# A change to a kernel

A Trainium2 kernel in Tile for eight cores. Each change is traced through the code before it is run; then its result is given, and at the end why.

## The inputs

From the reference program:

~~~python
D_MODEL = 1024
BATCH = 1
SEQ = 256
DEPTH = 1
DEC_BATCH = 1
DEC_SEQ = 2048
PAST_LEN = 128
D_MIX = D_MODEL
N_MIXERS = 4
D_BRANCH = D_MIX // N_MIXERS
N_GROUPS = 4
D_GROUP = D_BRANCH // N_GROUPS
POOL_WINDOWS = (2, 4, 8, 16)
CHUNK = 128
GRID_W = 64
NA_KH_MAX = 8
NA_KW = 16
N_IN_SLICES = 11
D_IN = N_IN_SLICES * D_BRANCH
RMS_EPS = 1e-6
LN_EPS = 1e-5
kernel_name = "hybrid_parallel_group_encoder"
_first_inputs = setup_float32
_narrow_inputs = setup_float32
_drawn_inputs = setup_float32
def setup_float32(seed: int = 0) -> dict:
    key = jax.random.key(0)
    ks = jax.random.split(key, 17)
    f32 = jnp.float32
    n = lambda k, s: jax.random.normal(k, s, f32)
    return {
        "x_prompt": n(ks[0], (BATCH, SEQ, D_MODEL)),
        "x_sample": n(ks[1], (DEC_BATCH, DEC_SEQ, D_MODEL)),
        "c_prompt": n(ks[2], (BATCH, D_MODEL)),
        "c_sample": n(ks[3], (DEC_BATCH, D_MODEL)),
        "norm_g": 1.0 + 0.02 * n(ks[4], (DEPTH, D_MODEL)),
        "w_ada": n(ks[5], (DEPTH, D_MODEL, 3 * D_MODEL)) * (0.5 * D_MODEL ** -0.5),
        "b_ada": 0.02 * n(ks[6], (DEPTH, 3 * D_MODEL)),
        "w_in": n(ks[7], (DEPTH, D_MODEL, D_IN)) * D_MODEL ** -0.5,
        "w_out": n(ks[8], (DEPTH, D_MIX, D_MODEL)) * D_MIX ** -0.5,
        "pool_w": n(ks[9], (DEPTH, N_GROUPS, D_GROUP, D_GROUP)) * D_GROUP ** -0.5,
        "pool_scale": 1.0 + 0.02 * n(ks[10], (DEPTH, D_BRANCH)),
        "sgu_norm_g": 1.0 + 0.02 * n(ks[11], (DEPTH, D_BRANCH)),
        "sgu_w": n(ks[12], (DEPTH, N_GROUPS, CHUNK, CHUNK)) * CHUNK ** -0.5,
        "sgu_b": 1.0 + 0.02 * n(ks[13], (DEPTH, N_GROUPS, CHUNK)),
        "fnet_w": n(ks[14], (DEPTH, N_GROUPS, D_GROUP, D_GROUP)) * D_GROUP ** -0.5,
        "na_rpb": 0.1 * n(ks[15], (DEPTH, N_GROUPS, 2 * NA_KH_MAX - 1, 2 * NA_KW - 1)),
        "final_norm_g": 1.0 + 0.02 * n(ks[16], (D_MODEL,)),
    }
def setup_float32(seed=0):
    import zlib
    import numpy as np
    out = dict(_first_inputs(seed))
    spreads = {}
    factors = {'norm_g': 8.0,
     'b_ada': 4.513,
     'pool_scale': 8.0,
     'sgu_norm_g': 8.0,
     'sgu_b': 8.0,
     'na_rpb': 8.0,
     'final_norm_g': 2.864}
    for name, (base, spread) in spreads.items():
        noise = np.random.default_rng([zlib.crc32(name.encode()), seed]).standard_normal(out[name].shape)
        drawn = base * np.exp(spread * noise) if base else spread * noise
        out[name] = __import__('jax').numpy.asarray(drawn.astype(out[name].dtype))
    for name, factor in factors.items():
        out[name] = (out[name] * factor).astype(out[name].dtype)
    return out
def setup_float32(seed=0):
    out = dict(_narrow_inputs(seed))
    wider = {'pool_scale': 4.62,
     'sgu_norm_g': 6.08,
     'sgu_b': 6.27,
     'na_rpb': 7.51,
     'final_norm_g': 3.37}
    for name, times in wider.items():
        mean = out[name].mean()
        out[name] = (mean + times * (out[name] - mean)).astype(out[name].dtype)
    return out
def setup_float32(seed=0):
    import zlib
    import numpy as np
    out = dict(_drawn_inputs(seed))
    spreads = {}
    factors = {}
    for name, (base, spread) in spreads.items():
        noise = np.random.default_rng([zlib.crc32(name.encode()), seed]).standard_normal(out[name].shape)
        drawn = base * np.exp(spread * noise) if base else spread * noise
        out[name] = __import__('jax').numpy.asarray(drawn.astype(out[name].dtype))
    for name, factor in factors.items():
        out[name] = (out[name] * factor).astype(out[name].dtype)
    return out
def setup_inputs():
    return {k: jnp.asarray(v).astype(jnp.bfloat16) for k, v in setup_float32(0).items()}
~~~

## The kernel

This version passes the check below.

~~~python
import numpy as np
import ml_dtypes
from concourse import mybir
import concourse.bass as bass
from concourse.libnrt import PhysicalAddress, get_dma_mask_from_physical, logical_to_physical_core_id
BF = mybir.dt.bfloat16
F32 = mybir.dt.float32
AF = mybir.ActivationFunctionType
ALU = mybir.AluOpType
AX = ("core_a", "core_b", "hbm")
G8 = [list(range(8))]
NEG = -1.0e30
def input_shard_spec():
    return {"w_ada": (None, None, AX), "b_ada": (None, AX)}
def _bf(a):
    return np.ascontiguousarray(np.asarray(a, dtype=np.float64).astype(np.float32)).astype(ml_dtypes.bfloat16)
def _tables():
    t = {}
    t["ident"] = _bf(np.eye(128))
    p = np.arange(128)[:, None, None]
    lt = np.arange(8)[None, :, None]
    l = lt * 128 + p
    par, m = np.meshgrid(np.arange(2), np.arange(128), indexing="ij")
    ct = np.zeros((8, 128, 8, 2, 256))
    for i in range(8):
        k = (256 * i + 2 * m + par).reshape(-1)[None, None, :]
        ang = 2 * np.pi * ((l * k) % 2048) / 2048
        ct[i, :, :, 0] = np.cos(ang)
        ct[i, :, :, 1] = np.sin(ang)
    t["dft"] = _bf(ct)
    pt = np.zeros((8, 128, 2, 2, 32))
    l2 = np.arange(2)[None, :, None] * 128 + np.arange(128)[:, None, None]
    for i in range(8):
        k = (32 * i + np.arange(32))[None, None, :]
        ang = 2 * np.pi * ((l2 * k) % 256) / 256
        pt[i, :, :, 0] = np.cos(ang)
        pt[i, :, :, 1] = np.sin(ang)
    c = np.arange(64)
    C = np.cos(2 * np.pi * np.outer(c, c) / 64)
    Sn = -np.sin(2 * np.pi * np.outer(c, c) / 64)
    bd = np.zeros((128, 2, 128))
    for h in range(2):
        bd[64 * h:64 * h + 64, 0, 64 * h:64 * h + 64] = C
        bd[64 * h:64 * h + 64, 1, 64 * h:64 * h + 64] = Sn
    hm = np.ones((8, 128, 32))
    hm[0, :, 0:8] = 0
    hm[7, :, 8:16] = 0
    hm[0, :, 16:24] = 0
    hm[7, :, 24:32] = 0
    ic = np.zeros((8, 128, 2, 288))
    for i in range(8):
        for g, w in enumerate((2, 4, 8, 16)):
            for L, n, o in ((2048, 256, 0), (256, 32, 256)):
                tt = n * i + np.arange(n)
                lo = np.clip(tt - w // 2, 0, L)
                hi = np.clip(tt - w // 2 + w, 0, L)
                ic[i, 64 * (g % 2):64 * (g % 2) + 64, g // 2, o:o + n] = 1.0 / (hi - lo)
    cm = np.zeros((128, 2, 40))
    for half in range(2):
        cc = 32 * half + 31 - np.arange(32)
        cst = np.clip(cc - 8, 0, 48)
        kc = np.arange(64)
        ok = (kc[None] >= cst[:, None]) & (kc[None] < cst[:, None] + 16)
        mm = np.where(ok, 0.0, NEG)
        cm[:, half] = np.tile(mm[:, (0 if half == 0 else 24):(40 if half == 0 else 64)], (4, 1))
    sel = np.zeros((8, 128, 4))
    sel[:, :, 1] = 1
    sel[:, :, 3] = 1
    sel[0, :, 0], sel[0, :, 1] = 1, 0
    sel[7, :, 2], sel[7, :, 3] = 1, 0
    rep = lambda a: np.broadcast_to(a.reshape(1, 128, -1), (8, 128, a.size // 128))
    t["blob"] = _bf(np.concatenate([hm, sel, rep(cm), rep(bd), ic.reshape(8, 128, -1), pt.reshape(8, 128, -1)], axis=2))
    return t
def kernel(tc, ins, outs):
    nc = tc.nc
    T = {k: nc.inline_tensor(v, name="tab_" + k) for k, v in _tables().items()}
    POOLE = [mybir.EngineType.Pool]
    def popc(m):
        return bin(m).count("1")
    def phys(arm, rank):
        base = arm.logical - arm.logical % 8
        return PhysicalAddress.from_phys(
            logical_to_physical_core_id(base + rank, arm.pa.node_id, trn_type="TRN2"), arm.pa.node_id)
    def send(cc, arm, d, dst, src, sem, local=None):
        t = phys(arm, d)
        m = get_dma_mask_from_physical(arm.pa.phys, t.phys)
        cc.remote_dma(dst, src, remote_sem=sem, pid=t.pnc, routing_id=t.rid, dma_engine_mask=m, local_sem=local)
        return popc(m)
    def expect(arm, plan):
        r = arm.logical % 8
        return sum(popc(get_dma_mask_from_physical(phys(arm, s).phys, arm.pa.phys))
                   for s in range(8) for e in plan(s) if e[0] == r)
    import contextlib
    es = contextlib.ExitStack()
    with es:
        es.enter_context(tc.manual_schedule())
        sb = es.enter_context(tc.sbuf_pool(name="sb", bufs=1))
        wk = es.enter_context(tc.sbuf_pool(name="wk", bufs=2))
        ps = es.enter_context(tc.psum_pool(name="ps", bufs=8))
        def S(name, shape, dt=BF):
            return sb.tile(shape, dt, name=name)
        def P(shape, dt=F32, name="pb"):
            return ps.tile(shape, dt, name=name, tag="bank")
        xe = S("xe", [128, 2, 8, 256])
        wada = xe[:].rearrange("p a b c -> p (a b c)")[:, 0:3072].rearrange("p (k c) -> p k c", k=8)
        cvec = S("cvec", [128, 2, 8])
        xt = S("xt", [128, 3, 1024])
        bada = S("bada", [1, 384])
        wsrc = ins["w_ada"][0].rearrange("(p k) c -> p k c", k=8)
        ident = S("ident", [128, 128])
        rows = S("rows", [12, 128])
        ones = S("ones", [1, 2])
        ssq = S("ssq", [128, 3], F32)
        mhalf = S("mhalf", [128, 1], F32)
        zz = S("zz", [1, 128])
        dmy = S("dmy", [1, 2])
        cth = S("cth", [128, 2, 8])
        csil = S("csil", [128, 2, 8])
        bdw = S("bdw", [128, 2, 2, 128])
        qbd = S("qbd", [128, 2, 9, 4, 32])
        pbias = S("pbias", [128, 4, 64])
        pbufs = [S("pb%d" % i, [128, 8, 64]) for i in range(4)]
        for tl, v in [(ones, 1.0), (mhalf, -0.5), (ssq, 1.0), (zz, 0.0), (qbd, 0.0), (bdw, 0.0), (pbias, NEG)] + [(pb, 0.0) for pb in pbufs]:
            nc.vector.memset(tl[:], v)
        nc.sync.dma_start(out=ident[:], in_=T["ident"][:, :])
        for h in range(2):
            nc.sync.dma_start(out=wada[:, 4 * h:4 * h + 4], in_=wsrc[:, 4 * h:4 * h + 4])
        nc.gpsimd.dma_start(out=cvec[:, 0, :], in_=ins["c_sample"][0].rearrange("(p k) -> p k", k=8))
        nc.gpsimd.dma_start(out=cvec[:, 1, :], in_=ins["c_prompt"][0].rearrange("(p k) -> p k", k=8))
        pidA = nc.scalar.partition_id()
        for t in range(2):
            nc.scalar.dma_start(out=xt[:, t, :], in_=ins["x_sample"][0, bass.ds(pidA * 256 + 128 * t, 128), :])
        nc.scalar.dma_start(out=xt[0:32, 2, :], in_=ins["x_prompt"][0, bass.ds(pidA * 32, 32), :])
        nc.scalar.dma_start(out=xt[32:40, 2, :], in_=ins["x_prompt"][0, bass.ds((pidA * 32 + 248) % 256, 8), :])
        pidP = nc.gpsimd.partition_id()
        nc.gpsimd.dma_start(out=xt[40:48, 2, :], in_=ins["x_prompt"][0, bass.ds((pidP * 32 + 32) % 256, 8), :])
        nc.gpsimd.dma_start(out=xt[48:56, 2, :], in_=ins["x_sample"][0, bass.ds((pidP * 256 + 2040) % 2048, 8), :])
        nc.gpsimd.dma_start(out=xt[56:64, 2, :], in_=ins["x_sample"][0, bass.ds((pidP * 256 + 256) % 2048, 8), :])
        nc.scalar.activation(out=dmy[:], in_=ones[:], func=AF.Gelu_apprx_tanh)
        nc.scalar.activation(out=cth[:], in_=cvec[:], func=AF.Tanh, scale=0.5)
        nc.vector.scalar_tensor_tensor(out=csil[:], in0=cth[:], scalar=1.0, in1=cvec[:], op0=ALU.add, op1=ALU.mult)
        nc.vector.tensor_scalar(out=csil[:], in0=csil[:], scalar1=0.5, scalar2=None, op0=ALU.mult)
        nc.sync.dma_start(out=bada[:], in_=ins["b_ada"][:, :])
        nc.sync.dma_start(out=rows[0:8], in_=ins["norm_g"][0].rearrange("(k p) -> k p", p=128))
        winb = S("winb", [128, 4, 8, 256])
        A_IN, A_G, B_U, B_V, B_G, C_IN, C_G, D_Q, D_K, D_V, D_G = range(11)
        ORDER = (D_V, D_K, C_IN, B_V, D_Q, A_IN, B_U, D_G, B_G, A_G, C_G)
        win = {s: winb[:, i % 4] for i, s in enumerate(ORDER)}
        def load_win(s):
            nc.sync.dma_start(out=win[s], in_=ins["w_in"][0][:, s * 256:(s + 1) * 256].rearrange("(k p) c -> p k c", p=128))
        load_win(D_V)
        nc.sync.dma_start(out=rows[8:10], in_=ins["pool_scale"][0].rearrange("(k p) -> k p", p=128))
        nc.sync.dma_start(out=rows[10:12], in_=ins["sgu_norm_g"][0].rearrange("(k p) -> k p", p=128))
        scr = nc.dram_tensor("rpb_scr", [1, 2048], BF)
        nc.gpsimd.dma_start(out=scr[0:1, 64:1924], in_=ins["na_rpb"].rearrange("o h a b -> o (h a b)"))
        pad = scr[0:1, 0:1]
        nc.gpsimd.dma_start(out=bass.AP(tensor=pad.tensor, offset=pad.offset, ap=[[2048, 1], [1924, 2], [1, 64]]), in_=zz[0:1, :].rearrange("o (a b) -> o a b", a=2))
        blob = S("blob", [128, 1076])
        pidS = nc.sync.partition_id()
        nc.sync.dma_start(out=blob[:], in_=T["blob"][bass.ds(pidS, 1)].rearrange("o p c -> (o p) c"))
        hmask = blob[:, 0:32]
        cmask = blob[:, 36:116].rearrange("p (h c) -> p h c", h=2)
        cs64 = blob[:, 116:372].rearrange("p (f c) -> p f c", f=2)
        icnt = blob[:, 372:948].rearrange("p (a c) -> p a c", a=2)
        dftp = blob[:, 948:1076].rearrange("p (l f c) -> p l f c", l=2, f=2)
        sel = S("sel", [128, 4], F32)
        btab = S("btab", [128, 2, 15, 40])
        rtab = S("rtab", [128, 15, 48])
        mod_s = S("mod_s", [128, 3, 2], F32)
        modl = S("modl", [128, 8, 6], F32)
        landx = S("landx", [128, 8, 512])
        vE = S("vE", [128, 6, 256])
        kT = [S("kT%d" % ct, [128, 12, 64]) for ct in range(2)]
        landkp = S("landkp", [128, 8, 64])
        landpp = S("landpp", [128, 2, 768])
        kp = S("kp", [128, 2, 32])
        gx = S("gx", [128, 2, 256])
        pp = S("pp", [32, 3, 256])
        halo = [ap for tl in (kT[0], kT[1]) for ap in (tl[:, 0:4, :], tl[:, 8:12, :])] + [vE[:, 0:2, :], vE[:, 4:6, :]]
        def plan_m(r):
            return [((r + j) % 8, modl[:, r, :], mod_s[:].rearrange("p t i -> p (t i)")) for j in range(8)]
        def plan_kv(r):
            out = []
            for d in range(8):
                prv = d - 1 if d else 1
                nxt = d + 1 if d < 7 else 6
                for src_rank, s0 in ((prv, 0), (nxt, 8)):
                    if src_rank == r:
                        for ct in range(2):
                            out.append((d, kT[ct][:, s0:s0 + 4, :], kT[ct][:, 4:8, :]))
                        out.append((d, vE[:, s0 // 2:s0 // 2 + 2, :], vE[:, 2:4, :]))
            for j in range(8):
                out.append(((r + j) % 8, landkp[:, r, :], kp[:].rearrange("p a b -> p (a b)")))
            return out
        def plan_x(r):
            return [((r + j) % 8, landx[:, r, :], gx[:].rearrange("p t c -> p (t c)")) for j in range(8)]
        def plan_p(r):
            return [((r + j) % 8, landpp[32 * (r % 4):32 * (r % 4) + 32, r // 4, :], pp[:].rearrange("p a b -> p (a b)")) for j in range(8)]
        ces = es.enter_context(contextlib.ExitStack())
        coll = ces.enter_context(tc.collective(replica_groups=G8, shared_outs=[modl[:], landx[:], landkp[:], landpp[:]] + halo, sems=5))
        def exchange(plan, sem, acq):
            for arm in tc.SwitchCoreId(POOLE, n=128):
                r = arm.logical % 8
                sent[arm.logical] = sent.get(arm.logical, 0) + sum(send(coll, arm, d, dst, src, sem, coll.sems[4]) for d, dst, src in plan(r))
                coll.wait_inc(sem, expect(arm, plan), acquire=acq)
        mps = P([128, 3, 2])
        for t in range(3):
            for k in range(8):
                nc.tensor.matmul(mps[:, t, :], wada[:, k, t * 128:(t + 1) * 128], csil[:, :, k], start=(k == 0), stop=False)
            nc.tensor.matmul(mps[:, t, :], bada[0:1, t * 128:(t + 1) * 128], ones[:], start=False, stop=True)
        junk = S("junk", [128, 1024])
        junk2 = S("junk2", [128, 1024])
        rstd = S("rstd", [128, 3], F32)
        xn = S("xn", [128, 3, 1024])
        NTOK = (128, 128, 64)
        cps = P([128, 16], BF)
        nc.tensor.transpose(cps[:, 0:8], rows[0:8], ident[0:8, 0:8])
        cols = S("cols", [128, 16], F32)
        def f_rstd(a, b):
            nc.vector.tensor_scalar(out=rstd[:, a:b], in0=ssq[:, a:b], scalar1=1.0 / 1024, scalar2=1e-6, op0=ALU.mult, op1=ALU.add)
            nc.gpsimd.tensor_tensor(out=rstd[:, a:b], in0=rstd[:, a:b], in1=mhalf[:].broadcast_to([128, b - a]), op=ALU.pow)
        def f_xn(t):
            n = NTOK[t]
            nc.vector.tensor_scalar(out=xn[0:n, t], in0=xt[0:n, t], scalar1=rstd[0:n, t:t + 1], scalar2=None, op0=ALU.mult)
        nc.scalar.activation(out=junk[:], in_=xt[:, 1], func=AF.Square, accum_out=ssq[:, 1:2])
        nc.vector.tensor_tensor_reduce(out=junk2[:], in0=xt[:, 0], in1=xt[:, 0], scale=1.0, scalar=0.0, op0=ALU.mult, op1=ALU.add, accum_out=ssq[:, 0:1])
        nc.scalar.activation(out=junk[0:64], in_=xt[0:64, 2], func=AF.Square, accum_out=ssq[0:64, 2:3])
        f_rstd(0, 1)
        nc.vector.tensor_copy(out=mod_s[:], in_=mps[:])
        for s in ORDER[1:4]:
            nc.vector.tensor_copy(out=win[s][0:1, 0, 0:1], in_=mod_s[0:1, 2, 0:1])
            load_win(s)
        sent = {}
        exchange(plan_m, coll.sems[0], [modl[:]])
        modv = modl[:].rearrange("p r (t i) -> p (r t) i", i=2)
        tpA = [P([128, 4, 256], BF), P([128, 4, 256], BF)]
        tpB = P([128, 8, 64], BF)
        f_xn(0)
        nc.vector.tensor_copy(out=cols[:, 0:8], in_=cps[:, 0:8])
        f_rstd(1, 3)
        f_xn(1)
        f_xn(2)
        for t in range(3):
            n = NTOK[t]
            for k in range(8):
                dst = tpA[k // 4][:, k % 4, t * 128:(t + 1) * 128] if t < 2 else tpB[:, k, :]
                nc.tensor.transpose(dst, xn[0:n, t, k * 128:(k + 1) * 128], ident[0:n, 0:n])
        for h in range(4):
            src = scr[0:1, 0:1]
            src = bass.AP(tensor=src.tensor, offset=src.offset + 64 - 24 + 465 * h, ap=[[1, 32], [31, 15], [1, 48]])
            nc.scalar.dma_start(out=rtab[32 * h:32 * h + 32], in_=src)
        amul = S("amul", [128, 8, 2], F32)
        nc.vector.scalar_tensor_tensor(out=amul[:], in0=modv[:, 8:16, :], scalar=1.0,
                                       in1=cols[:, 0:8].rearrange("p (k o) -> p k o", o=1).broadcast_to([128, 8, 2]),
                                       op0=ALU.add, op1=ALU.mult)
        hT = S("hT", [128, 8, 320])
        sguw = S("sguw", [128, 4, 128])
        nc.sync.dma_start(out=sguw[:], in_=ins["sgu_w"][0].rearrange("h p q -> p h q"))
        for which, nm in ((0, "pool_w"), (1, "fnet_w")):
            for h in range(2):
                nc.sync.dma_start(out=bdw[64 * h:64 * h + 64, which, :, 64 * h:64 * h + 64],
                                  in_=ins[nm][0].rearrange("(ct h) c d -> h c ct d", h=2)[h])
        bB = S("bB", [128, 2, 128])
        for h in range(2):
            srcb = ins["sgu_b"][0, h:h + 1, :]
            nc.sync.dma_start(out=bB[64 * h:64 * h + 64], in_=bass.AP(tensor=srcb.tensor, offset=srcb.offset, ap=[[0, 64], [256, 2], [1, 128]]))
        for k in range(8):
            src = tpA[k // 4][:, k % 4, :]
            if k < 4:
                nc.vector.tensor_scalar(out=hT[:, k, 0:256], in0=src, scalar1=amul[:, k, 0:1], scalar2=modv[:, k, 0:1], op0=ALU.mult, op1=ALU.add)
            else:
                nc.scalar.activation(out=hT[:, k, 0:256], in_=src, func=AF.Identity, scale=amul[:, k, 0:1], bias=modv[:, k, 0:1])
        for lo, hi, idx in ((256, 304, 1), (304, 320, 0)):
            n = hi - lo
            nc.vector.tensor_tensor(out=hT[:, :, lo:hi], in0=tpB[:, :, lo - 256:hi - 256], in1=amul[:, :, idx:idx + 1].broadcast_to([128, 8, n]), op=ALU.mult)
            nc.vector.tensor_tensor(out=hT[:, :, lo:hi], in0=hT[:, :, lo:hi], in1=modv[:, 0:8, idx:idx + 1].broadcast_to([128, 8, n]), op=ALU.add)
        gb = S("gb", [128, 8, 2])
        nc.vector.tensor_scalar(out=gb[:], in0=modv[:, 16:24, :], scalar1=0.5, scalar2=None, op0=ALU.mult)
        for half in range(2):
            nc.gpsimd.tensor_tensor(out=btab[:, half], in0=rtab[:, :, 8 - 8 * half:48 - 8 * half], in1=cmask[:, half:half + 1, :].broadcast_to([128, 15, 40]), op=ALU.add)
        bias = S("bias", [128, 4, 2, 8, 40])
        for a in range(4):
            nc.gpsimd.tensor_copy(out=bias[:, a], in_=btab[:, :, 3:11, :])
        nc.gpsimd.tensor_copy(out=pbias[:, :, bass.ds((pidP % 2) * 24, 40)], in_=btab[:, bass.ds(pidP % 2, 1), bass.ds(7 - pidP // 2, 4), :].rearrange("p o r c -> p (o r) c"))
        def proj_ch(s, ct, n=288):
            p_ = P([128, 512])
            for k in range(8):
                nc.tensor.matmul(p_[:, 0:n], win[s][:, k, ct * 128:(ct + 1) * 128], hT[:, k, 0:n], start=(k == 0), stop=(k == 7))
            return p_
        def proj_tok(s, t):
            p_ = P([128, 512])
            for k in range(8):
                nc.tensor.matmul(p_[:, 0:256], hT[:, k, t * 128:t * 128 + 128], win[s][:, k, :], start=(k == 0), stop=(k == 7))
            return p_
        prm = P([128, 3, 2, 32])
        def proj_prm(i, s):
            for ct in range(2):
                for k in range(8):
                    nc.tensor.matmul(prm[:, i, ct, :], win[s][:, k, ct * 128:(ct + 1) * 128], hT[:, k, 256:288], start=(k == 0), stop=(k == 7))
        for t in range(2):
            p_ = proj_tok(D_V, t)
            nc.scalar.copy(out=vE[:, 2 + t, :], in_=p_[:, 0:256])
        proj_prm(1, D_V)
        load_win(D_Q)
        for ct in range(2):
            p_ = proj_ch(D_K, ct)
            nc.scalar.copy(out=kT[ct][:, 4:8, :].rearrange("p s c -> p (s c)"), in_=p_[:, 0:256])
            nc.vector.tensor_copy(out=kp[:, ct, :], in_=p_[:, 256:288])
        exchange(plan_kv, coll.sems[1], halo + [landkp[:]])
        load_win(A_IN)
        gBt = S("gBt", [128, 1024])
        gB = gBt[:]
        for hf in range(2):
            gps = P([128, 512])
            for k in range(4):
                nc.tensor.matmul(gps[:, k * 128:(k + 1) * 128], gb[:, 4 * hf + k, 0:1].broadcast_to([128, 128]), ident[:], start=True, stop=True)
            nc.scalar.copy(out=gB[:, hf * 512:(hf + 1) * 512], in_=gps[:])
        wout = S("wout", [128, 8, 1024])
        dft = S("dft", [128, 8, 2, 256])
        fng = S("fng", [128, 1024])
        dsrc = T["dft"][bass.ds(pidS, 1)].rearrange("o p a b c -> (o p) a b c")
        def load_wout(i):
            nc.sync.dma_start(out=wout[:, 2 * i:2 * i + 2], in_=ins["w_out"][0].rearrange("(k p) c -> p k c", p=128)[:, 2 * i:2 * i + 2])
        nc.vector.tensor_copy(out=sel[:], in_=blob[:, 32:36])
        for a in range(4):
            for lo, hi, d0, c0 in ((0, 4 - a, 11, 0), (8 - a, 8, 3 - a, 2)):
                if hi <= lo:
                    continue
                v = bias[:, a, :, lo:hi, :]
                nc.vector.tensor_scalar(out=v, in0=v, scalar1=sel[:, c0 + 1:c0 + 2], scalar2=None, op0=ALU.mult)
                for half in range(2):
                    nc.vector.scalar_tensor_tensor(out=bias[:, a, half, lo:hi, :], in0=btab[:, half, d0:d0 + hi - lo, :], scalar=sel[:, c0:c0 + 1], in1=bias[:, a, half, lo:hi, :], op0=ALU.mult, op1=ALU.add)
        for t in range(2):
            p_ = proj_tok(C_IN, t)
            nc.scalar.copy(out=gx[:, t, :], in_=p_[:, 0:256])
        exchange(plan_x, coll.sems[2], [landx[:]])
        proj_prm(0, C_IN)
        load_win(B_U)
        gv = S("gv", [128, 3, 256], F32)
        for t in range(2):
            p_ = proj_tok(B_V, t)
            nc.scalar.activation(out=gv[:, t], in_=p_[:, 0:256], func=AF.Gelu_apprx_tanh)
        proj_prm(2, B_V)
        load_win(D_G)
        load_wout(0)
        load_wout(1)
        prs = S("prs", [128, 3, 2, 32])
        nc.vector.tensor_copy(out=prs[:], in_=prm[:])
        def f_dq(ct):
            p_ = proj_ch(D_Q, ct)
            for hh in range(2):
                sl = slice(64 * hh, 64 * hh + 64)
                src = p_[sl, 0:288].rearrange("p (t q) -> p t q", q=32)[:, :, ::-1]
                if hh:
                    nc.scalar.mul(out=qbd[sl, ct, :, 2 * ct + hh, :], in_=src, mul=0.125)
                else:
                    nc.vector.tensor_scalar(out=qbd[sl, ct, :, 2 * ct + hh, :], in0=src, scalar1=0.125, scalar2=None, op0=ALU.mult)
        f_dq(0)
        prt = P([32, 3, 2, 128], BF)
        for i in range(3):
            for ct in range(2):
                nc.tensor.transpose(prt[:, i, ct, :], prs[:, i, ct, :], ident[:])
        nc.scalar.activation(out=gv[0:32, 2], in_=prt[:, 2].rearrange("p a b -> p (a b)"), func=AF.Gelu_apprx_tanh)
        nc.vector.tensor_copy(out=pp[:, 0:2, :].rearrange("p a b -> p (a b)"), in_=prt[:, 0:2].rearrange("p a b c -> p (a b c)"))
        vnt = S("vnt", [128, 2, 256])
        mv = S("mv", [128, 3, 2], F32)
        nc.vector.memset(mv[:], 1.0)
        lrs = S("lrs", [128, 3], F32)
        for t in range(3):
            n = 128 if t < 2 else 32
            st = wk.tile([128, 6], F32, name="st")
            nc.vector.bn_stats(out=st[0:n], in_=gv[0:n, t])
            nc.vector.bn_aggr(out=mv[0:n, t], in_=st[0:n])
        nc.vector.tensor_scalar(out=lrs[:], in0=mv[:, :, 1], scalar1=1e-5, scalar2=None, op0=ALU.add)
        nc.gpsimd.tensor_tensor(out=lrs[:], in0=lrs[:], in1=mhalf[:].broadcast_to([128, 3]), op=ALU.pow)
        f_dq(1)
        for t in (2, 0, 1):
            n = 128 if t < 2 else 32
            dst = vnt[:, t, :] if t < 2 else pp[:, 2, :]
            nc.vector.tensor_scalar(out=dst, in0=gv[0:n, t], scalar1=mv[0:n, t, 0:1], scalar2=lrs[0:n, t:t + 1], op0=ALU.subtract, op1=ALU.mult)
        exchange(plan_p, coll.sems[3], [landpp[:]])
        vO = S("vO", [128, 5, 256])
        nc.gpsimd.dma_start(out=vO[0:64], in_=vE[64:128, 0:5, :])
        nc.gpsimd.dma_start(out=vO[64:128], in_=vE[0:64, 1:6, :])
        load_win(B_G)
        abuf = S("abuf", [128, 2, 272])
        abufp = S("abufp", [128, 2, 48])
        for ct in range(2):
            p_ = proj_ch(A_IN, ct, 320)
            nc.scalar.copy(out=abuf[:, ct, 8:264], in_=p_[:, 0:256])
            nc.scalar.copy(out=abufp[:, ct, 8:40], in_=p_[:, 256:288])
            nc.vector.tensor_tensor(out=abufp[:, ct, 0:8], in0=p_[:, 288:296], in1=hmask[:, 0:8], op=ALU.mult)
            nc.vector.tensor_tensor(out=abufp[:, ct, 40:48], in0=p_[:, 296:304], in1=hmask[:, 8:16], op=ALU.mult)
            nc.vector.tensor_tensor(out=abuf[:, ct, 0:8], in0=p_[:, 304:312], in1=hmask[:, 16:24], op=ALU.mult)
            nc.vector.tensor_tensor(out=abuf[:, ct, 264:272], in0=p_[:, 312:320], in1=hmask[:, 24:32], op=ALU.mult)
        load_win(A_G)
        xpT = S("xpT", [128, 8, 32])
        load_wout(2)
        load_wout(3)
        xpp = P([128, 8, 32], BF)
        for k in range(8):
            nc.tensor.transpose(xpp[:, k, :], xt[0:32, 2, k * 128:(k + 1) * 128], ident[0:32, 0:32])
        nc.scalar.copy(out=xpT[:], in_=xpp[:])
        cps2 = P([128, 16], BF)
        nc.tensor.transpose(cps2[:, 0:12], rows[:], ident[0:12, 0:12])
        nc.vector.tensor_copy(out=cols[:, 8:12], in_=cps2[:, 8:12])
        pscale = cols[:, 8:10]
        sgug = cols[:, 10:12]
        pl = S("pl", [128, 2, 288])
        g_ = nc.gpsimd
        for buf, n, o in ((abuf, 256, 0), (abufp, 32, 256)):
            W = n + 16
            s2 = wk.tile([128, 2, 272], BF, name="s2")
            s4 = wk.tile([128, 2, 272], BF, name="s4")
            s8 = wk.tile([128, 272], BF, name="s8")
            s16 = wk.tile([128, 272], BF, name="s16")
            g_.tensor_tensor(out=s2[:, :, 1:W], in0=buf[:, :, 0:W - 1], in1=buf[:, :, 1:W], op=ALU.add)
            g_.tensor_tensor(out=s4[:, :, 2:W - 1], in0=s2[:, :, 1:W - 2], in1=s2[:, :, 3:W], op=ALU.add)
            g_.tensor_tensor(out=s8[:, 4:W - 3], in0=s4[:, 1, 2:W - 5], in1=s4[:, 1, 6:W - 1], op=ALU.add)
            g_.tensor_tensor(out=s16[:, 8:W - 8], in0=s8[:, 4:W - 12], in1=s8[:, 12:W - 4], op=ALU.add)
            for src, sl, ct in ((s2[0:64, 0], slice(0, 64), 0), (s4[64:128, 0], slice(64, 128), 0), (s8[0:64], slice(0, 64), 1), (s16[64:128], slice(64, 128), 1)):
                g_.tensor_tensor(out=pl[sl, ct, o:o + n], in0=src[:, 8:8 + n], in1=icnt[sl, ct, o:o + n], op=ALU.mult)
            g_.tensor_tensor(out=pl[:, :, o:o + n], in0=pl[:, :, o:o + n], in1=buf[:, :, 8:8 + n], op=ALU.subtract)
        wos = S("wos", [128, 8, 1024])
        for k in range(5):
            g_.tensor_tensor(out=wos[:, k, :], in0=wout[:, k, :], in1=gB, op=ALU.mult)
        def f_wos(k):
            nc.vector.tensor_tensor(out=wos[:, k, :], in0=wout[:, k, :], in1=gB, op=ALU.mult)
        yT = S("yT", [128, 8, 288])
        u = S("u", [128, 2, 288])
        sg = {nm: S("sg_" + nm, [128, 2, 288]) for nm in "abcd"}
        def f_bu(ct):
            p_ = proj_ch(B_U, ct)
            return lambda: nc.scalar.activation(out=u[:, ct, :], in_=p_[:, 0:288], func=AF.Gelu_apprx_tanh)
        def f_gate(s, nm, ct):
            p_ = proj_ch(s, ct)
            def fin_():
                th = wk.tile([128, 288], BF, name="th")
                nc.scalar.activation(out=th[:], in_=p_[:, 0:288], func=AF.Tanh, scale=0.5)
                nc.vector.scalar_tensor_tensor(out=sg[nm][:, ct, :], in0=th[:], scalar=1.0, in1=p_[:, 0:288], op0=ALU.add, op1=ALU.mult)
                if nm == "b" and ct == 1:
                    nc.vector.tensor_tensor(out=u[:], in0=u[:], in1=sg["b"][:], op=ALU.mult)
            return fin_
        for ct in range(2):
            f_bu(ct)()
        load_win(C_G)
        for i in range(2):
            nc.sync.dma_start(out=dft[:, 4 * i:4 * i + 4], in_=dsrc[:, 4 * i:4 * i + 4])
        nc.sync.dma_start(out=fng[:], in_=ins["final_norm_g"][:].rearrange("(o d) -> o d", o=1).broadcast_to([128, 1024]))
        fill = [lambda ct=ct, s=s, nm=nm: f_gate(s, nm, ct) for s, nm in ((D_G, "d"), (B_G, "b"), (A_G, "a"), (C_G, "c")) for ct in range(2)]
        ppb = S("ppb", [128, 4, 64])
        tiles = [None] + [(a, half) for a in range(4) for half in range(2)]
        st_ = {}
        opst = {}
        def att_scores(j):
            if tiles[j] is None:
                s_ps = P([128, 4, 64])
                for ct in range(2):
                    nc.tensor.matmul(s_ps[:], qbd[:, ct, 8].rearrange("p h q -> p (h q)"), landkp[:, :, ct * 32:ct * 32 + 32], start=(ct == 0), stop=(ct == 1))
                bb, W, pb = pbias[:], 256, ppb[:]
            else:
                a, half = tiles[j]
                kc0 = 24 * half
                s_ps = P([128, 8, 40])
                for ct in range(2):
                    nc.tensor.matmul(s_ps[:], qbd[:, ct, 2 * a + half].rearrange("p h q -> p (h q)"), kT[ct][:, a:a + 8, kc0:kc0 + 40], start=(ct == 0), stop=(ct == 1))
                bb, W, pb = bias[:, a, half], 320, pbufs[half * 2 + a % 2][:, :, kc0:kc0 + 40]
            st_[j] = (s_ps, bb, W, pb)
        def att_softmax(j):
            s_ps, bb, W, pb = st_[j]
            sc = wk.tile([128, 320], F32, name="sc")
            nm_ = wk.tile([128, 1], F32, name="nm_")
            fl = lambda ap: ap.rearrange("p r c -> p (r c)")
            nc.vector.tensor_tensor_reduce(out=sc[:, 0:W], in0=fl(s_ps[:]), in1=fl(bb), scale=-1.0, scalar=3.0e38, op0=ALU.add, op1=ALU.min, accum_out=nm_[:])
            sm = wk.tile([128, 1], F32, name="sm")
            nc.scalar.activation(out=pb, in_=sc[:, 0:W].rearrange("p (r c) -> p r c", c=W // (8 if W == 320 else 4)), func=AF.Exp, scale=-1.0, bias=nm_[:], accum_out=sm[:])
            st_[j] = sm
        def att_diag(j):
            sm = st_[j]
            nc.vector.reciprocal(out=sm[:], in_=sm[:])
            dg = wk.tile([128, 128], BF, name="dg")
            nc.vector.tensor_scalar(out=dg[:], in0=ident[:], scalar1=sm[:], scalar2=None, op0=ALU.mult)
            st_[j] = dg
        def att_tr(j):
            dg = st_[j]
            nb = 2 if tiles[j] is None else 4
            if tiles[j] is None:
                pb = ppb
            else:
                a, half = tiles[j]
                pb = pbufs[half * 2 + a % 2]
            pt = P([128, 4, 128])
            for b in range(nb):
                nc.tensor.matmul(pt[:, b, :], pb[:, 2 * b:2 * b + 2, :].rearrange("p r c -> p (r c)"), dg[:], start=True, stop=True)
            pts = wk.tile([128, 4, 128], BF, name="pts")
            nc.scalar.copy(out=pts[:, 0:nb], in_=pt[:, 0:nb])
            st_[j] = pts
        def att_pv(j):
            pts = st_[j]
            if tiles[j] is None:
                ops = P([128, 2, 64])
                for ct in range(2):
                    for b in range(2):
                        nc.tensor.matmul(ops[:, ct, :], landpp[:, b, 256 + ct * 128:384 + ct * 128], pts[:, b, ct * 64:ct * 64 + 64], start=(b == 0), stop=(b == 1))
                for hh in range(2):
                    sl = slice(64 * hh, 64 * hh + 64)
                    nc.vector.tensor_tensor(out=yT[sl, 6:8, 256:288], in0=ops[sl, :, 32 * hh:32 * hh + 32][:, :, ::-1], in1=sg["d"][sl, :, 256:288], op=ALU.mult)
                return
            a, half = tiles[j]
            if half == 0:
                opst[a] = P([128, 2, 2, 64])
            ops = opst[a]
            vv = vE if a % 2 == 0 else vO
            for ct in range(2):
                for b in range(4):
                    nc.tensor.matmul(ops[:, ct, half, :], vv[:, a // 2 + b, ct * 128:(ct + 1) * 128], pts[:, b, ct * 64:ct * 64 + 64], start=(b == 0), stop=(b == 3))
            if half == 1:
                for hh in range(2):
                    sl = slice(64 * hh, 64 * hh + 64)
                    nc.vector.tensor_tensor(out=yT[sl, 6:8, a * 64:a * 64 + 64].rearrange("p c (h q) -> p c h q", q=32), in0=ops[sl, :, :, 32 * hh:32 * hh + 32][:, :, :, ::-1], in1=sg["d"][sl, :, a * 64:a * 64 + 64].rearrange("p c (h q) -> p c h q", q=32), op=ALU.mult)
        lx = landx[:].rearrange("p r (t c) -> p (r t) c", t=2)
        cw = S("cw", [128, 2, 2, 128])
        sc_s = float(1.0 / np.sqrt(2048.0 * 64.0))
        sc_p = float(1.0 / np.sqrt(256.0 * 64.0))
        pq = S("pq", [128, 2, 2, 288])
        def f_fold(i):
            nc.vector.tensor_tensor(out=xe[:, i], in0=lx[:, 0:8, :], in1=lx[:, 8:16, :], op=ALU.subtract if i else ALU.add)
        def f_cw():
            cwps = P([128, 2, 2, 128])
            for f in range(2):
                for ct in range(2):
                    nc.tensor.matmul(cwps[:, f, ct, :], cs64[:, f, :], bdw[:, 1, ct, :], start=True, stop=True)
            nc.scalar.copy(out=cw[:], in_=cwps[:])
        def f_dft(ct, f):
            p_ = P([128, 512])
            for par in range(2):
                for lt in range(8):
                    nc.tensor.matmul(p_[:, par * 128:(par + 1) * 128], xe[:, par, lt, ct * 128:(ct + 1) * 128], dft[:, lt, f, par * 128:(par + 1) * 128], start=(lt == 0), stop=(lt == 7))
            for lt in range(2):
                nc.tensor.matmul(p_[:, 256:288], landpp[:, lt, ct * 128:(ct + 1) * 128], dftp[:, lt, f, :], start=(lt == 0), stop=(lt == 1))
            def fin_():
                nc.scalar.mul(out=pq[:, f, ct, 0:256], in_=p_[:, 0:256], mul=sc_s)
                nc.scalar.mul(out=pq[:, f, ct, 256:288], in_=p_[:, 256:288], mul=sc_p)
            return fin_
        pidV = nc.vector.partition_id()
        swT = S("swT", [128, 4, 128])
        swTp = S("swTp", [128, 4, 32])
        bBp = S("bBp", [128, 2, 32])
        landvn = S("landvn", [128, 256])
        def f_sgu0():
            swps = P([128, 4, 128], BF)
            for h in range(4):
                nc.tensor.transpose(swps[:, h, :], sguw[:, h, :], ident[:])
            nc.scalar.copy(out=swT[:], in_=swps[:])
            nc.vector.tensor_copy(out=swTp[:], in_=swT[:, :, bass.ds((pidV % 4) * 32, 32)])
            nc.vector.tensor_copy(out=bBp[:], in_=bB[:, :, bass.ds((pidV % 4) * 32, 32)])
            nc.vector.tensor_copy(out=landvn[:], in_=landpp[:, bass.ds(pidV // 4, 1), 512:768].rearrange("p o c -> p (o c)"))
        def f_sgu(ct):
            p_ = P([128, 2, 256])
            q_ = P([128, 64])
            for t in range(2):
                nc.tensor.matmul(p_[:, t, :], vnt[:, t, ct * 128:(ct + 1) * 128], swT[:, 2 * ct:2 * ct + 2, :], start=True, stop=True)
            nc.tensor.matmul(q_[:], landvn[:, ct * 128:(ct + 1) * 128], swTp[:, 2 * ct:2 * ct + 2, :], start=True, stop=True)
            def fin_():
                for hh in range(2):
                    sl = slice(64 * hh, 64 * hh + 64)
                    nc.vector.scalar_tensor_tensor(out=yT[sl, 2 + ct, 0:256].rearrange("p (t q) -> p t q", t=2), in0=p_[sl, :, hh * 128:hh * 128 + 128], scalar=sgug[sl, ct:ct + 1], in1=bB[sl, ct:ct + 1, :].broadcast_to([64, 2, 128]), op0=ALU.mult, op1=ALU.add)
                    nc.vector.scalar_tensor_tensor(out=yT[sl, 2 + ct, 256:288], in0=q_[sl, hh * 32:hh * 32 + 32], scalar=sgug[sl, ct:ct + 1], in1=bBp[sl, ct, :], op0=ALU.mult, op1=ALU.add)
                nc.vector.tensor_tensor(out=yT[:, 2 + ct, :], in0=yT[:, 2 + ct, :], in1=u[:, ct, :], op=ALU.mult)
            return fin_
        def f_poolproj():
            for ct in range(2):
                p_ = P([128, 512])
                nc.tensor.matmul(p_[:, 0:288], bdw[:, 0, ct, :], pl[:, ct, :], start=True, stop=True)
                nc.vector.scalar_tensor_tensor(out=yT[:, ct, :], in0=p_[:, 0:288], scalar=pscale[:, ct:ct + 1], in1=sg["a"][:, ct, :], op0=ALU.mult, op1=ALU.mult)
        def f_fz():
            for ct in range(2):
                p_ = P([128, 512])
                for f in range(2):
                    nc.tensor.matmul(p_[:, 0:288], cw[:, f, ct, :], pq[:, f, ct, :], start=(f == 0), stop=(f == 1))
                nc.vector.tensor_tensor(out=yT[:, 4 + ct, 0:256].rearrange("p (m r) -> p r m", r=2), in0=p_[:, 0:256].rearrange("p (r m) -> p r m", r=2), in1=sg["c"][:, ct, 0:256].rearrange("p (m r) -> p r m", r=2), op=ALU.mult)
                nc.vector.tensor_tensor(out=yT[:, 4 + ct, 256:288], in0=p_[:, 256:288], in1=sg["c"][:, ct, 256:288], op=ALU.mult)
        fin0 = winb[:].rearrange("p a b c -> p (a b c)").rearrange("p (r d) -> p r d", r=8)
        finA = xe[:].rearrange("p a b c -> p (a b c)").rearrange("p (r d) -> p r d", r=4)
        finB = dft[:].rearrange("p a b c -> p (a b c)").rearrange("p (r d) -> p r d", r=4)
        def fin(t, rows, r0, r1):
            if t == 0:
                return fin0[rows, r0:r1, :]
            return finA[rows, r0:r1, :] if r0 < 4 else finB[rows, r0 - 4:r1 - 4, :]
        finp = hT[:].rearrange("p a b -> p (a b)")[:, 0:2048].rearrange("p (t d) -> p t d", t=2)
        fo = [xn[:, t] for t in range(3)]
        KO = (0, 1, 2, 3, 4, 5, 6, 7)
        nfs = [0]
        def new_fs():
            nfs[0] += 1
            return S("fs%d" % nfs[0], [128, 4], F32)
        def sq_act(fs, c, src, rows):
            nc.scalar.activation(out=junk[rows, c * 512:(c + 1) * 512], in_=src[rows], func=AF.Square, accum_out=fs[rows, c:c + 1])
        def norm_p(fs, rows):
            nc.vector.tensor_scalar(out=fs[rows, 2:3], in0=fs[rows, 0:1], scalar1=fs[rows, 1:2], scalar2=1024e-6, op0=ALU.add, op1=ALU.add)
            nc.gpsimd.tensor_tensor(out=fs[rows, 3:4], in0=fs[rows, 2:3], in1=mhalf[rows], op=ALU.pow)
        def norm_b(fs, t, halves, rows):
            for c in range(2):
                cs = slice(c * 512, (c + 1) * 512)
                nc.vector.scalar_tensor_tensor(out=fo[t][rows, cs], in0=halves[c][rows], scalar=fs[rows, 3:4], in1=fng[rows, cs], op0=ALU.mult, op1=ALU.mult)
        halves = [[], []]
        def f_out(t, c, k0, k1, rows=None):
            cs = slice(c * 512, (c + 1) * 512)
            if k0 == 0:
                halves[t].append(P([128, 512])[:])
                nc.tensor.matmul(halves[t][c], ident[:], xt[:, t, cs], start=True, stop=False)
            r = rows or slice(0, 128)
            for k in range(k0, k1):
                nc.tensor.matmul(halves[t][c][r], yT[:, k, t * 128 + r.start:t * 128 + r.stop], wos[:, k, cs], start=False, stop=(k == 7))
        pst = {}
        def f_po():
            po = P([128, 8, 32])
            for j in range(8):
                for q, k in enumerate(KO):
                    nc.tensor.matmul(po[:, j, :], wout[:, k, j * 128:(j + 1) * 128], yT[:, k, 256:288], start=(q == 0), stop=(q == 7))
            rp = S("rp", [128, 8, 32], F32)
            rpb = S("rpb", [128, 8, 32])
            def fin_():
                nc.vector.tensor_tensor(out=rp[:], in0=po[:], in1=gb[:, :, 1:2].broadcast_to([128, 8, 32]), op=ALU.mult)
                nc.vector.tensor_tensor(out=rpb[:], in0=rp[:], in1=xpT[:], op=ALU.add)
            pst["rpb"] = rpb
            return fin_
        def f_po2():
            pot = P([32, 8, 128], BF)
            for j in range(8):
                nc.tensor.transpose(pot[:, j, :], pst["rpb"][:, j, :], ident[:])
            potf = pot[:].rearrange("p a b -> p (a b)")
            pst["pot"] = [potf[:, 0:512], potf[:, 512:1024]]
        def close_first():
            for arm in tc.SwitchCoreId(POOLE, n=128):
                coll.wait_inc(coll.sems[4], sent[arm.logical], acquire_for_writing=[mod_s[:], kp[:], gx[:], pp[:], kT[0][:, 4:8, :], kT[1][:, 4:8, :], vE[:, 2:4, :]], block_collective=True)
            ces.close()
        F = lambda fn, *x: (lambda: fn(*x))
        fl = lambda i: fill[i]
        slots = {
            0: [fl(0), fl(1), fl(2)],
            1: [f_sgu0, fl(3), fl(4)],
            2: [fl(5), fl(6), F(f_sgu, 0)],
            3: [F(f_sgu, 1), fl(7), F(f_dft, 0, 0)],
            4: [F(f_dft, 0, 1), F(f_dft, 1, 0), f_cw],
        }
        dve_extra = {1: [F(f_fold, 0)], 2: [F(f_fold, 1)], 3: [F(f_wos, 5)], 4: [F(f_wos, 6), F(f_wos, 7)]}
        run = lambda f: f() if f else None
        for j in range(5):
            f1, f2, f3 = slots[j]
            if j:
                att_tr(j - 1)
            att_scores(j)
            att_softmax(j)
            e1 = run(f1)
            if j:
                att_pv(j - 1)
            run(e1)
            e2 = run(f2)
            att_diag(j)
            for f in dve_extra.get(j, []):
                f()
            run(e2)
            run(run(f3))
        AL, LO, HI, PR = slice(0, 128), slice(0, 64), slice(64, 128), slice(0, 32)
        grp = lambda r: (r + 2) // 2 - 1
        def send_out(piece, t, rows):
            for arm in tc.SwitchCoreId(POOLE, n=128):
                r = arm.logical % 8
                if r:
                    send(cc, arm, 0, fin(t, rows, r, r + 1)[:, 0, :], fo[t][rows], cc.sems[1 + 4 * piece + grp(r)])
        att_tr(4)
        att_scores(5)
        att_softmax(5)
        e = f_dft(1, 1)
        att_pv(4)
        att_diag(5)
        e()
        close_first()
        cc = es.enter_context(tc.collective(replica_groups=G8, shared_outs=[finp, fin0, finA, finB], sems=13))
        f_poolproj()
        f_out(0, 0, 0, 4)
        f_fz()
        nc.vector.tensor_scalar(out=fng[:], in0=fng[:], scalar1=32.0, scalar2=None, op0=ALU.mult)
        att_tr(5)
        att_scores(6)
        att_softmax(6)
        f_out(0, 0, 4, 8)
        fs0 = new_fs()
        att_pv(5)
        sq_act(fs0, 0, halves[0][0], AL)
        att_diag(6)
        f_out(0, 1, 0, 8)
        att_tr(6)
        sq_act(fs0, 1, halves[0][1], AL)
        att_scores(7)
        att_softmax(7)
        norm_p(fs0, AL)
        po_fin = f_po()
        att_diag(7)
        norm_b(fs0, 0, halves[0], AL)
        send_out(0, 0, AL)
        att_pv(6)
        po_fin()
        f_out(1, 0, 0, 6)
        att_tr(7)
        att_scores(8)
        att_softmax(8)
        f_po2()
        f_out(1, 1, 0, 3)
        att_pv(7)
        f_out(1, 1, 3, 6)
        att_diag(8)
        fs2 = new_fs()
        for c in range(2):
            sq_act(fs2, c, pst["pot"][c], PR)
        norm_p(fs2, PR)
        f_out(1, 0, 6, 8, LO)
        att_tr(8)
        f_out(1, 1, 6, 8, LO)
        norm_b(fs2, 2, pst["pot"], PR)
        for arm in tc.SwitchCoreId(POOLE, n=128):
            r = arm.logical % 8
            send(cc, arm, 0, finp[32 * (r % 4):32 * (r % 4) + 32, r // 4, :], fo[2][PR, :], cc.sems[0])
        fsA, fsB = new_fs(), new_fs()
        for c in range(2):
            nc.scalar.copy(out=junk2[LO, c * 512:(c + 1) * 512], in_=halves[1][c][LO])
        att_pv(8)
        nc.scalar.activation(out=junk[LO], in_=junk2[LO], func=AF.Square, accum_out=fsA[LO, 0:1])
        f_out(1, 0, 6, 8, HI)
        f_out(1, 1, 6, 8, HI)
        nc.vector.tensor_scalar(out=fsA[LO, 2:3], in0=fsA[LO, 0:1], scalar1=1024e-6, scalar2=None, op0=ALU.add)
        nc.gpsimd.tensor_tensor(out=fsA[LO, 3:4], in0=fsA[LO, 2:3], in1=mhalf[LO], op=ALU.pow)
        sq_act(fsB, 0, halves[1][0], HI)
        sq_act(fsB, 1, halves[1][1], HI)
        norm_p(fsB, HI)
        nc.vector.tensor_scalar(out=junk2[LO], in0=junk2[LO], scalar1=fsA[LO, 3:4], scalar2=None, op0=ALU.mult)
        nc.vector.tensor_tensor(out=fo[1][LO], in0=junk2[LO], in1=fng[LO], op=ALU.mult)
        send_out(1, 1, LO)
        nc.scalar.mul(out=junk2[HI, 512:1024], in_=halves[1][1][HI], mul=fsB[HI, 3:4])
        nc.vector.scalar_tensor_tensor(out=fo[1][HI, 0:512], in0=halves[1][0][HI], scalar=fsB[HI, 3:4], in1=fng[HI, 0:512], op0=ALU.mult, op1=ALU.mult)
        nc.vector.tensor_tensor(out=fo[1][HI, 512:1024], in0=junk2[HI, 512:1024], in1=fng[HI, 512:1024], op=ALU.mult)
        send_out(2, 1, HI)
        PIECES = [(0, AL), (1, LO), (1, HI)]
        for arm in tc.SwitchCoreId(POOLE, n=128):
            if arm.logical % 8 == 0:
                pc = lambda s_: popc(get_dma_mask_from_physical(phys(arm, s_).phys, arm.pa.phys))
                cc.wait_inc(cc.sems[0], sum(pc(s_) for s_ in range(8)), acquire=[finp])
                for i, (t, rows) in enumerate(PIECES):
                    for g in range(4):
                        rs = [r for r in range(1, 8) if grp(r) == g]
                        cc.wait_inc(cc.sems[1 + 4 * i + g], sum(pc(r) for r in rs), acquire=[fin(t, rows, rs[0], rs[-1] + 1)])
        osrc = outs[1][0].rearrange("(r t p) d -> t p r d", r=8, t=2)
        for i, (t, rows) in enumerate(PIECES):
            nc.sync.dma_start(cond=(pidS < 1), out=osrc[t, rows, 0, :], in_=fo[t][rows])
            for g in range(4):
                rs = [r for r in range(1, 8) if grp(r) == g]
                nc.sync.dma_start(cond=(pidS < 1), out=osrc[t, rows, rs[0]:rs[-1] + 1, :], in_=fin(t, rows, rs[0], rs[-1] + 1))
            if i == 0:
                nc.sync.dma_start(cond=(pidS < 1), out=outs[0][0].rearrange("(t p) d -> p t d", p=128), in_=finp)
~~~

## The check

Each version is built for the chip and then run in the instruction-level simulator with its race detector on. The run must end, and the outputs must be finite and agree with the reference within bounds. A version can fail by a data race, a semaphore race, a deadlock, NaN or inf, wrong values, a read of memory that it has not written, or a refusal by the build. The simulator fills memory that was never written with NaN and refuses most reads of bytes that still belong to an earlier tile. Tile gives a tile its slot at its first write; tiles of one tag take their slots in the order in which the code first writes them, while other ready work may be reordered; a deadlock over slots is found when the kernel is built. The race detector takes semaphore waits and drains, with what follows from them, as order. Queue order serves between TensorE's matmuls and transposes, except in the row-tile case below; on another engine it does not order a compute instruction's write after an earlier compute instruction's read, whatever the distance. It also counts as data races, when nothing orders them, two engines on one PSUM bank and 32-partition quadrant, reads included; two matmuls from different row tiles of one tiling mode into one bank and quadrant; and two Pool instructions in which different Q7 cores both read or both write the same 16 partitions, the cores being counted from each operand's start partition. A wait on an engine's compute instruction covers its earlier compute instructions. Most reads of SBUF or PSUM bytes last written under another tensor's name are refused, padding included.

## Change 1, to the kernel above

~~~diff
--- before.py
+++ after.py
@@ -395,8 +395,6 @@
             nc.vector.tensor_tensor(out=abuf[:, ct, 264:272], in0=p_[:, 312:320], in1=hmask[:, 24:32], op=ALU.mult)
         load_win(A_G)
         xpT = S("xpT", [128, 8, 32])
-        load_wout(2)
-        load_wout(3)
         xpp = P([128, 8, 32], BF)
         for k in range(8):
             nc.tensor.transpose(xpp[:, k, :], xt[0:32, 2, k * 128:(k + 1) * 128], ident[0:32, 0:32])
@@ -422,7 +420,7 @@
                 g_.tensor_tensor(out=pl[sl, ct, o:o + n], in0=src[:, 8:8 + n], in1=icnt[sl, ct, o:o + n], op=ALU.mult)
             g_.tensor_tensor(out=pl[:, :, o:o + n], in0=pl[:, :, o:o + n], in1=buf[:, :, 8:8 + n], op=ALU.subtract)
         wos = S("wos", [128, 8, 1024])
-        for k in range(5):
+        for k in range(4):
             g_.tensor_tensor(out=wos[:, k, :], in0=wout[:, k, :], in1=gB, op=ALU.mult)
         def f_wos(k):
             nc.vector.tensor_tensor(out=wos[:, k, :], in0=wout[:, k, :], in1=gB, op=ALU.mult)
@@ -444,6 +442,10 @@
         for ct in range(2):
             f_bu(ct)()
         load_win(C_G)
+        load_wout(2)
+        load_wout(3)
+        for k in range(4, 7):
+            g_.tensor_tensor(out=wos[:, k, :], in0=wout[:, k, :], in1=gB, op=ALU.mult)
         for i in range(2):
             nc.sync.dma_start(out=dft[:, 4 * i:4 * i + 4], in_=dsrc[:, 4 * i:4 * i + 4])
         nc.sync.dma_start(out=fng[:], in_=ins["final_norm_g"][:].rearrange("(o d) -> o d", o=1).broadcast_to([128, 1024]))
@@ -595,9 +597,9 @@
             nfs[0] += 1
             return S("fs%d" % nfs[0], [128, 4], F32)
         def sq_act(fs, c, src, rows):
-            nc.scalar.activation(out=junk[rows, c * 512:(c + 1) * 512], in_=src[rows], func=AF.Square, accum_out=fs[rows, c:c + 1])
+            nc.scalar.activation(out=junk[rows, c * 512:(c + 1) * 512], in_=src[rows], func=AF.Square, scale=1.0 / 32, accum_out=fs[rows, c:c + 1])
         def norm_p(fs, rows):
-            nc.vector.tensor_scalar(out=fs[rows, 2:3], in0=fs[rows, 0:1], scalar1=fs[rows, 1:2], scalar2=1024e-6, op0=ALU.add, op1=ALU.add)
+            nc.vector.tensor_scalar(out=fs[rows, 2:3], in0=fs[rows, 0:1], scalar1=fs[rows, 1:2], scalar2=1e-6, op0=ALU.add, op1=ALU.add)
             nc.gpsimd.tensor_tensor(out=fs[rows, 3:4], in0=fs[rows, 2:3], in1=mhalf[rows], op=ALU.pow)
         def norm_b(fs, t, halves, rows):
             for c in range(2):
@@ -639,29 +641,32 @@
         fl = lambda i: fill[i]
         slots = {
             0: [fl(0), fl(1), fl(2)],
-            1: [f_sgu0, fl(3), fl(4)],
-            2: [fl(5), fl(6), F(f_sgu, 0)],
-            3: [F(f_sgu, 1), fl(7), F(f_dft, 0, 0)],
+            1: [fl(3), fl(4), f_sgu0],
+            2: [fl(5), F(f_sgu, 0), fl(6)],
+            3: [fl(7), F(f_sgu, 1), F(f_dft, 0, 0)],
             4: [F(f_dft, 0, 1), F(f_dft, 1, 0), f_cw],
         }
-        dve_extra = {1: [F(f_fold, 0)], 2: [F(f_fold, 1)], 3: [F(f_wos, 5)], 4: [F(f_wos, 6), F(f_wos, 7)]}
+        dve_extra = {1: [F(f_fold, 0)], 2: [F(f_fold, 1)], 4: [F(f_wos, 7)]}
         run = lambda f: f() if f else None
+        e3 = None
         for j in range(5):
             f1, f2, f3 = slots[j]
             if j:
                 att_tr(j - 1)
             att_scores(j)
             att_softmax(j)
+            run(e3)
             e1 = run(f1)
             if j:
                 att_pv(j - 1)
-            run(e1)
             e2 = run(f2)
             att_diag(j)
+            run(e1)
             for f in dve_extra.get(j, []):
                 f()
             run(e2)
-            run(run(f3))
+            e3 = run(f3)
+        run(e3)
         AL, LO, HI, PR = slice(0, 128), slice(0, 64), slice(64, 128), slice(0, 32)
         grp = lambda r: (r + 2) // 2 - 1
         def send_out(piece, t, rows):
@@ -681,7 +686,6 @@
         f_poolproj()
         f_out(0, 0, 0, 4)
         f_fz()
-        nc.vector.tensor_scalar(out=fng[:], in0=fng[:], scalar1=32.0, scalar2=None, op0=ALU.mult)
         att_tr(5)
         att_scores(6)
         att_softmax(6)
@@ -726,10 +730,10 @@
         for c in range(2):
             nc.scalar.copy(out=junk2[LO, c * 512:(c + 1) * 512], in_=halves[1][c][LO])
         att_pv(8)
-        nc.scalar.activation(out=junk[LO], in_=junk2[LO], func=AF.Square, accum_out=fsA[LO, 0:1])
+        nc.scalar.activation(out=junk[LO], in_=junk2[LO], func=AF.Square, scale=1.0 / 32, accum_out=fsA[LO, 0:1])
         f_out(1, 0, 6, 8, HI)
         f_out(1, 1, 6, 8, HI)
-        nc.vector.tensor_scalar(out=fsA[LO, 2:3], in0=fsA[LO, 0:1], scalar1=1024e-6, scalar2=None, op0=ALU.add)
+        nc.vector.tensor_scalar(out=fsA[LO, 2:3], in0=fsA[LO, 0:1], scalar1=1e-6, scalar2=None, op0=ALU.add)
         nc.gpsimd.tensor_tensor(out=fsA[LO, 3:4], in0=fsA[LO, 2:3], in1=mhalf[LO], op=ALU.pow)
         sq_act(fsB, 0, halves[1][0], HI)
         sq_act(fsB, 1, halves[1][1], HI)
~~~

### Trace

Step 1. Hunks in order.
- H1: `load_wout(2)` and `load_wout(3)` leave the place after `load_win(A_G)`; they touch `wout[:, 4:8]` on the sync queue.
- H2: the Pool loop filling `wos` shrinks from `range(5)` to `range(4)`.
- H3: after `load_win(C_G)` both loads reappear, followed by Pool products for k = 4, 5, 6.
- H4: `sq_act` gains `scale=1.0 / 32`; `norm_p` adds 1e-6 in place of 1024e-6.
- H5: slots 1 to 3 are permuted; `f_wos` 5 and 6 go; `run(e1)` moves behind `att_diag`; the third item's closure `e3` runs in the next trip, or after the loop. PSUM tag "bank" and wk tag "th" are touched.
- H6: the multiplication of `fng` by 32 goes.
- H7: the `fsA` square gets the same scale, and its epsilon becomes 1e-6.

Step 2. H1 to H3: is every `wos` slice written once, from loaded data? Pool writes 0..3, then `range(4, 7)` writes 4, 5, 6; `dve_extra` keeps `4: [F(f_wos, 7)]`. All eight are covered. `load_wout(2)` fills wout 4:6 and `load_wout(3)` fills 6:8, both printed before the products for 4..6 and before `f_wos(7)`. The first reader of k = 4 is `f_out(0, 0, 4, 8)`, after the loop. `f_po` reads `wout` itself, later still. Tile places the DMA semaphore waits for these read-after-write pairs, so the data are present.

Step 3. Can the moved loads close a cycle? The sync queue holds `load_win(C_G)` ahead of them. C_G is index 10 in ORDER, slot 10 % 4 = 2, last used by B_U (index 6). That load waits for the `f_bu` matmuls, which stand before it and need `win[B_U]`, `hT` and PSUM banks released by earlier ACT and DVE reads. None of these needs the later Pool products. Pool then waits for wout; its next work is `close_first`, whose increments come from exchanges issued earlier. No edge points forward, so the question ends there.

Step 4. New Pool neighbours: the products for 4..6 follow 0..3 directly. Each operand is [128, 1024], bf16, in SBUF, starting at partition 0, so core k serves the same 16 partitions in each, and the outputs are disjoint. The preceding `pl` operations at partitions 64:128 touch other tensors, but put other Q7 cores on the same partitions; the products for 0..3 already followed them in the version that passes. The Trainium skill warns that consecutive Pool instructions are no barrier between Q7 cores; nothing here reads another Pool product. The next Pool compute, `norm_p`, works on `fs` and `mhalf`. No pair meets on the same bytes with a write.

Step 5. H5, trips by hand, with live PSUM banks out of 8.
- j=0: s0 is allocated and read by softmax; e1 = gate d0, e2 = gate d1 (2 live); diag; both closures run. e3 = gate b0, 1 live.
- j=1: b0 live; pt0 is allocated and copied; s1 is allocated and read; `run(e3)` frees b0. e1 = gate b1; `att_pv(0)` takes and frees ops; e2 = gate a0; both run. e3 = `f_sgu0`, which frees its swps internally and returns None.
- j=2: pt1, s2; e1 = gate a1; `att_pv(1)` allocates opst[0], which stays; e2 = `f_sgu(0)` with p_ and q_, so 4 live; all but opst[0] are freed. e3 = gate c0: 2 live.
- j=3: pt2 and s3 bring at most 4; c0 runs; e1 = c1; `att_pv(2)` finishes opst[0]; e2 = `f_sgu(1)`, two banks; e3 = `f_dft(0, 0)`, 1 live.
- j=4: pt3, s4 bring at most 3; the dft closure runs; e1 = dft(0,1), opst[1], e2 = dft(1,0): 3 live; both run; `f_cw` frees its bank and returns None. The final `run(e3)` does nothing.
The peak is far below 8, and every needed release stands before the next claim. Only opst[1] goes on, as it must.

Step 6. Do deferred closures still precede their readers?
- `sg["d"]`: both halves are written in j=0; `att_pv(0)` reads them in j=1.
- `u *= sg["b"]` fires in gate b1's closure, late in j=1; b0's closure ran earlier that trip through `run(e3)`. `f_sgu(0)` reads `u` in j=2.
- `swT`, `swTp`, `bBp`, `landvn` are written at the end of j=1; the first use outside `f_sgu0` is `f_sgu(0)` in j=2.
- `xe`: folds 0 and 1 run in j=1 and j=2; `f_dft(0, 0)` reads both in j=3.
- `sg["a"]` is complete in j=2, and `sg["c"]` in j=3 (c0 by `run(e3)`, c1 by `run(e1)`); `f_poolproj` and `f_fz` come after the loop.
- `pq`: (0,0) early in j=4, the next two later in j=4, (1,1) by `e()` after the loop; `cw` from j=4. `f_fz` follows.
Python closures capture the correct `p_` and `ct`, since each call has its own frame.

Step 7. Engine order and wk slots: "th" has two buffers; each closure allocates one, writes it by tanh and reads it by DVE at once. In j=1 DVE runs softmax(1), gate b0, pv(0), diag, gate b1, gate a0; ACT runs copy pts0, exp(1), tanh b0, tanh b1, tanh a0. Diag waits for exp, which precedes the tanhs. For `sm` and `dg`, the holders of j and j-1 are at most two. In a gate, DVE's read of `p_` depends on `th`, so ACT and DVE do not read the bank together. Deferred dft reads are ACT only, the sgu ones DVE only. The Trainium skill's PSUM collision rule is therefore met by data dependence or bank release.

Step 8. H4, H6 and H7, arithmetic: formerly sum(x²) + 1024e-6, power -0.5, times 32·g. Now sum((x/32)²) = sum(x²)/1024, plus 1e-6, power -0.5, which is exactly 32 times the old factor; `fng` loses exactly 32. Does any path miss one half? fs0, fs2 and fsB pass through `sq_act` and `norm_p`; fsA has both of its lines altered. The input norm keeps its own 1/1024 in `f_rstd`. An immediate scale is legal on ACT for PSUM and SBUF inputs alike. All four agree.

Step 9. Removing the `fng` product also removes an early DVE wait on its DMA. The first reader becomes `norm_b(fs0, 0, ...)`, under the same tensor name, and Tile puts the DMA wait there.

Step 10. Do remote landings overtake reads? fin0, finA, finB and finp alias winb, xe, dft and hT. The last reads (gate c1 for winb and hT, `f_dft(1, 1)` for xe and dft) all stand before `cc` opens, and the collective's shared_outs list names the four views. Semaphore counts are untouched.

Step 11. No fault was found. The riskiest new access is the deferred `u` and `sg` chain into `f_sgu(0)`; it is closed by `run(e3)` standing before `run(e1)` in trip 1. The PSUM rotation stays near half full. The forecast is that the version passes.

Verdict before the run: it passes the check (chance of passing: 92 in 100).

### Result

The version passed the check.

## Why change 1 passed

A near version read memory that it had not written, or went out of bounds:

~~~text
concourse.bass_interp.WorkerFailure: Worker process crashed during simulation: 3 (exit code 1), 5 (exit code 1)
Worker 3 raised RuntimeError: Attempt to read data for sbuf tensor wout_3451 (id: 54) accessed memory that's uninitialized
(The other workers' errors are in this exception's `raised`, and on stderr.)
~~~

From that version to this one:

~~~diff
--- before.py
+++ after.py
@@ -421,5 +421,5 @@
             g_.tensor_tensor(out=pl[:, :, o:o + n], in0=pl[:, :, o:o + n], in1=buf[:, :, 8:8 + n], op=ALU.subtract)
         wos = S("wos", [128, 8, 1024])
-        for k in range(7):
+        for k in range(4):
             g_.tensor_tensor(out=wos[:, k, :], in0=wout[:, k, :], in1=gB, op=ALU.mult)
         def f_wos(k):
@@ -445,4 +445,6 @@
         load_wout(2)
         load_wout(3)
+        for k in range(4, 7):
+            g_.tensor_tensor(out=wos[:, k, :], in0=wout[:, k, :], in1=gB, op=ALU.mult)
         for i in range(2):
             nc.sync.dma_start(out=dft[:, 4 * i:4 * i + 4], in_=dsrc[:, 4 * i:4 * i + 4])
~~~

The easiest place to break was the Pool read of `wout[:, k, :]` for k = 4, 5, 6. `load_wout(2)` fills slices 4 and 5 and `load_wout(3)` fills 6 and 7; both calls now stand after `load_win(C_G)`. The version keeps the read behind them: the first Pool loop is `for k in range(4)`, which needs only the slices of `load_wout(0)` and `load_wout(1)`, and `for k in range(4, 7)` follows the two later loads. The remaining slice, `f_wos, 7`, is later still.

The near version kept `for k in range(7)` in the early place. Tile's order follows accesses already written in the code, so a read placed before the load has no earlier writer to wait for. Its message says that worker 3's read of `wout_3451` "accessed memory that's uninitialized". The slice is not named; likely it is k = 4, the first one not loaded. Worker 5's text is not printed.

The rule comes from the message and the check's statement that unwritten memory may as a rule not be read; Tile's dependency tracking supplies the wait once the load comes first.

The rest holds: each gate closure precedes its readers, and dividing the squares by 32² with epsilon 1e-6 gives the factor that the removed `fng` product supplied.

On a chip. No chip run of this version is shown, and a pass in the simulator leaves that open.

The trace in hindsight. Step 2 decided it: it places both loads "before the products for 4..6", the order that the near version lacked. Step 7's list for trip 1 leaves out `f_fold(0)`, the `u` product and the copies of `f_sgu0`. Recounted: C_G is index 10, slot 2, shared with B_U at index 6; live PSUM banks peak at 4 in trips 2 and 3; the scale gives exactly 32 times the old factor on all four norm paths. Step 11 ranked the `u` and `sg` chain as riskiest, while the near run shows a failure at the `wout` read, which step 2 had already closed. The pass bears out step 3's absence of a deadlock, and the build found no deadlock over slots in step 5's rotation; neither one counts the live banks.

To carry over. When loads move later in a Tile kernel, list the slices each one fills and check that every reader, including the far end of a loop range, stands after the load in the code; a reader left ahead gets no wait for that load.
